# A change to a kernel

A Trainium2 kernel in raw Bass. Each change is traced through the code before it is run; then its result is given, and at the end why.

## The inputs

From the reference program:

~~~python
D_MODEL = 1024
BATCH = 1
SEQ = 512
DEPTH = 1
GRID_W = 64
CTX_LEN = 256
RET_HEADS = 4
RET_DK = D_MODEL // RET_HEADS
RET_DV = 2 * D_MODEL // RET_HEADS
RET_CHUNK = 128
DIFF_DH = 64
DIFF_HEADS = D_MODEL // (2 * DIFF_DH)
DIFF_DV = 2 * DIFF_DH
Q_BLOCK = 128
N_EXPERTS = 32
TOP_K = 4
D_FF = D_MODEL
SWIGLU_LIMIT = 7.0
SWIGLU_ALPHA = 1.702
MOE_BLOCK = 128
ROPE_BASE = 10000.0
EPS = 1e-6
RET_QK_W = RET_HEADS * RET_DK
RET_V_W = RET_HEADS * RET_DV
DIFF_QK_W = DIFF_HEADS * 2 * DIFF_DH
DIFF_V_W = DIFF_HEADS * DIFF_DV
IN_SPLITS = (RET_QK_W, RET_QK_W, RET_V_W, RET_V_W, DIFF_QK_W, DIFF_QK_W, DIFF_V_W, D_MODEL, D_MODEL)
IN_COLS = sum(IN_SPLITS)
kernel_name = "hybrid_retention_diffattn_moe_dit_block"
_drawn_inputs = setup_inputs
def setup_inputs(seed: int = 0) -> dict:
    key = jax.random.key(seed)
    ks = jax.random.split(key, 32)
    f32 = jnp.float32
    nrm = lambda k, shape, s: jax.random.normal(k, shape, f32) * s
    decay_base = jnp.asarray(np.log(2.0 ** (5 + np.arange(RET_HEADS)) - 1.0), f32)
    return {
        "x": nrm(ks[0], (BATCH, SEQ, D_MODEL), 1.0),
        "c": nrm(ks[1], (BATCH, D_MODEL), 1.0),
        "ctx": nrm(ks[2], (BATCH, CTX_LEN, D_MODEL), 1.0),
        "c_ctx": nrm(ks[3], (D_MODEL,), 1.0),
        "norm1_g": 1.0 + nrm(ks[4], (DEPTH, D_MODEL), 0.1),
        "norm2_g": 1.0 + nrm(ks[5], (DEPTH, D_MODEL), 0.1),
        "w_mod": nrm(ks[6], (DEPTH, D_MODEL, 6 * D_MODEL), 0.5 * D_MODEL ** -0.5),
        "b_mod": nrm(ks[7], (DEPTH, 6 * D_MODEL), 0.02),
        "w_in": nrm(ks[8], (DEPTH, D_MODEL, IN_COLS), D_MODEL ** -0.5),
        "ret_decay_logit": decay_base[None, None, :] + nrm(ks[9], (DEPTH, 2, RET_HEADS), 0.1),
        "ret_norm_g": 1.0 + nrm(ks[10], (DEPTH, RET_HEADS, RET_DV), 0.1),
        "diff_q_norm_g": 1.0 + nrm(ks[11], (DEPTH, DIFF_DH), 0.1),
        "diff_k_norm_g": 1.0 + nrm(ks[12], (DEPTH, DIFF_DH), 0.1),
        "diff_lambda": nrm(ks[13], (DEPTH, 4, DIFF_DH), 0.1),
        "diff_norm_g": 1.0 + nrm(ks[14], (DEPTH, DIFF_DV), 0.1),
        "w_br_ret": nrm(ks[15], (DEPTH, RET_V_W, D_MODEL), RET_V_W ** -0.5),
        "w_br_diff": nrm(ks[16], (DEPTH, DIFF_V_W, D_MODEL), DIFF_V_W ** -0.5),
        "w_out": nrm(ks[17], (DEPTH, D_MODEL, D_MODEL), D_MODEL ** -0.5),
        "router_w": nrm(ks[18], (DEPTH, D_MODEL, N_EXPERTS), D_MODEL ** -0.5),
        "router_b": nrm(ks[19], (DEPTH, N_EXPERTS), 0.01),
        "exp_w1": nrm(ks[20], (DEPTH, N_EXPERTS, D_MODEL, 2 * D_FF), D_MODEL ** -0.5),
        "exp_b1": nrm(ks[21], (DEPTH, N_EXPERTS, 2 * D_FF), 0.02),
        "exp_w2": nrm(ks[22], (DEPTH, N_EXPERTS, D_FF, D_MODEL), D_FF ** -0.5),
        "exp_b2": nrm(ks[23], (DEPTH, N_EXPERTS, D_MODEL), 0.02),
    }
def setup_inputs(seed=0):
    import zlib
    import numpy as np
    out = dict(_drawn_inputs(seed))
    spreads = {}
    factors = {'ret_norm_g': 3.147,
     'diff_q_norm_g': 5.822,
     'diff_k_norm_g': 6.012,
     'diff_lambda': 8.0,
     'diff_norm_g': 2.776,
     'router_b': 4.099,
     'exp_b1': 8.0,
     'exp_b2': 8.0}
    for name, (base, spread) in spreads.items():
        noise = np.random.default_rng([zlib.crc32(name.encode()), seed]).standard_normal(out[name].shape)
        drawn = base * np.exp(spread * noise) if base else spread * noise
        out[name] = __import__('jax').numpy.asarray(drawn.astype(out[name].dtype))
    for name, factor in factors.items():
        out[name] = (out[name] * factor).astype(out[name].dtype)
    return out
~~~

## The kernel

This version passes the check below. Parts that the changes do not touch are left out, as marked.

~~~python
from contextlib import ExitStack
import concourse.bass as bass
from concourse import mybir
F32 = mybir.dt.float32
F32R = mybir.dt.float32r
BF16 = mybir.dt.bfloat16
I32 = mybir.dt.int32
U32 = mybir.dt.uint32
ALU = mybir.AluOpType
ACT = mybir.ActivationFunctionType
AX = mybir.AxisListType
P = 128
D = 1024
KC = D // P
L = 512
LT = L // P
C = 256
CT = C // P
T = L + C
TT = T // P
COL = 512
KH = 4
NRAW = 4
NSPL = 2
ERAW = 6
ESPL = 4
RET_HEADS = 4
DK = D // RET_HEADS
DV = 2 * D // RET_HEADS
GRID_W = 64
GRID_H = L // GRID_W
DH = 64
HG = 4
GROUPS = 2
N_EXPERTS = 32
TOP_K = 4
LIMIT = 7.0
ALPHA = 1.702
EPS = 1e-6
LAMBDA_INIT = 0.2
MAX_BLOCKS = L * TOP_K // P - 1 + N_EXPERTS
OVER = MAX_BLOCKS - N_EXPERTS
ITEMS = MAX_BLOCKS + 1
RQ, RK, RV, RG, DQ, DKK, DVV, GA, GB = 0, 1024, 2048, 4096, 6144, 7168, 8192, 9216, 10240
MOD0, MOD_N = 0, 24
RET0, RET_N = 24, 8
# ... lines 47 to 51 left out
C_ID = 0
C_TRI = C_ID + P
C_WIN = C_TRI + P
WIN = 2 * L - P
C_ROPE_R = C_WIN + WIN
C_ROPE_D = C_ROPE_R + 2 * GRID_H + 2 * GRID_W
C_IOTA = C_ROPE_D + LT * 2 * DH
C_TOK = C_IOTA + N_EXPERTS
C_THR = C_TOK + LT
C_CODE = C_THR + 1
C_EXP = C_CODE + 1
C_EYE3 = C_EXP + 1
N_CONST = C_EYE3 + N_EXPERTS
A_WORDS = 17920
A_X, A_BMOD, A_SQ = 0, 6144, 12288
A_RAWQK = 0
A_QT, A_KT, A_V, A_GATE, A_DEC, A_TMP = 3072, 4096, 5632, 8704, 10752, 12288
A_ACC = A_WORDS - 4096
A_PROB = 0
A_AT = 3072
A_OY, A_DV, A_DQT, A_DKT = 4608, 5632, 8704, 10752
A_ACC2 = 0
A_XN = 4096
A_GFB, A_GAB, A_A2B, A_SH2B = 8192, 9216, 10240, 11264
A_H2T = 0
A_HT = 12288
A_BIAS = 14336
A_BSRC, A_BR = 10240, 1024
A_TX = 13824
A_GAP = 13312
A_RT = 15872
A_EW = 10240
A_XG, A_Y, A_GS, A_LS, A_TH, A_AC = 0, 1024, 2048, 2560, 3072, 9216
def at(i, per, k):
    return i * per + k
class Steps:
    def __init__(self, eng, sem, base=0):
        self.eng, self.sem, self.base, self.k = eng, sem, base, 0
    def did(self, ins):
        ins.then_inc(self.sem, 1)
        self.k += 1
    def wait(self):
        self.eng.wait_ge(self.sem, self.base + self.k)
def build(nc, a, scratch):
    mod_d, h2_d, list_d, acc_d, accr_d = scratch
    ctx = ExitStack()
    with ctx:
        def sb(name, shape, dt=F32):
            return ctx.enter_context(nc.sbuf_tensor(name, shape, dt))
        def sem(name):
            return ctx.enter_context(nc.semaphore(name))
        cst = sb("cst", [P, N_CONST])
        raw = sb("raw", [P, NRAW, KH, COL])
        whi = sb("whi", [P, NSPL, KH, COL], F32R)
        wlo = sb("wlo", [P, NSPL, KH, COL], F32R)
        hhi = sb("hhi", [P, KC, T], F32R)
# ... lines 108 to 110 left out
        ar = sb("ar", [P, A_WORDS])
        cc = sb("cc", [P, KC, 2])
        ct = sb("ct", [P, KC, 2])
        mcols = sb("mcols", [P, 5, KC])
        ones = sb("ones", [P, 16])
        ss = sb("ss", [P, 16])
        sm = sb("sm", [P, 16])
        rs = sb("rs", [P, 16])
# ... lines 119 to 123 left out
        lam = sb("lam", [P, 8])
        nmx = sb("nmx", [P, 2, 2])
        den = sb("den", [P, 2, 2])
        rd = sb("rd", [P, 2, 2])
        sel = sb("sel", [P, P], BF16)
        small = sb("small", [P, 32])
        def F(off, *shape):
            n = 1
            for s in shape:
                n *= s
            v = ar[:, off:off + n]
            if len(shape) == 1:
                return v
            names = "abc"[:len(shape)]
            return v.rearrange("p (%s) -> p %s" % (" ".join(names), " ".join(names)),
                               **{names[k]: shape[k] for k in range(len(shape) - 1)})
        ps = ctx.enter_context(nc.psum_tensor("ps", [P, 8, 512], F32))
# ... lines 141 to 148 left out
        mod_stored = sem("mod_stored")
        mod_cols = sem("mod_cols")
# ... lines 151 to 163 left out
        mod_rows = sem("mod_rows")
# ... lines 165 to 169 left out
        h_lo = sem("h_lo")
        mod_vec = sem("mod_vec")
        pre_done = sem("pre_done")
        r_head = sem("r_head")
        r_exp = sem("r_exp")
        r_arg = sem("r_arg")
        r_step = sem("r_step")
# ... lines 177 to 214 left out
        ov_done = sem("ov_done")
        ob_out = sem("ob_out")
        ob_sum = sem("ob_sum")
        ob_rstd = sem("ob_rstd")
        yd_done = sem("yd_done")
# ... lines 220 to 290 left out
        def R(*shape):
            n = 1
            for x in shape:
                n *= x
            rt[0] += n
            assert rt[0] <= A_WORDS
            return F(rt[0] - n, *shape)
# ... lines 298 to 314 left out
        def act_gate(act, hi, used, base, done):
            per = 0
            for cg in range(2):
                hi(base, per, 0, 2 * cg + 2)
                hi(base, per, 0, 2 * cg + 3)
                used(base, per, 0, 2 * cg + 1)
                for f in range(4):
                    c = 4 * cg + f
                    if c >= 2:
                        act.wait_ge(gg_out, done + c - 1)
                    act.activation(F(A_TMP if base == GA0 else A_OY, 2, 512)[:, c % 2, :], ps[:, c, :],
                                   ACT.Tanh, scale=0.5).then_inc(gg_tanh, 1)
        def bias_thirds(dve, tl, bias):
            V = nc.vector
# ... lines 329 to 346 left out
        def dve_gate(dve, lo, base, done):
            V = nc.vector
# ... lines 349 to 367 left out
        def _(sp):
            def load(src, base, per, i, j, cols=COL):
                m = base - RET0 + j - NRAW + 1
                if base == MOD0:
                    if j >= NRAW:
                        sp.wait_ge(mod_used, j - NRAW + 1)
                elif isinstance(i, int) and per * i + base - RET0 + j < NRAW:
                    sp.wait_ge(mod_used, MOD_N - NRAW + j + 1)
                else:
                    sp.wait_ge(hi_made, at(i, per, m))
                    sp.wait_ge(lo_made, at(i, per, m))
                dst = raw[:, j % NRAW, :, :]
                if cols != COL:
                    dst = dst.rearrange("p k (s n) -> p (k s) n", n=cols)
                sp.dma_start(dst, src).then_inc(raw_loaded[j % NRAW], 16)
            def rows(w, r0, c0, n=COL):
                return w[r0:r0 + KH * P, c0:c0 + n].rearrange("(k p) n -> p k n", p=P)
            w_in, w_mod = a["w_in"], a["w_mod"]
# ... lines 386 to 390 left out
            for j in range(NRAW, MOD_N):
                load(rows(w_mod, (j % 2) * KH * P, (j // 2) * COL), MOD0, 0, 0, j)
            def ret_head(h, js):
                for j in js:
                    if j < 2:
                        load(w_in[:, bass.ds(h * DK + (RQ, RK)[j], DK)].rearrange("(k p) n -> p k n", p=P),
                             RET0, RET_N, h, j, cols=DK)
                    elif j < 6:
                        c0 = RV if j < 4 else RG
                        load(w_in[(j % 2) * KH * P:(j % 2 + 1) * KH * P, bass.ds(h * DV + c0, DV)].rearrange(
                            "(k p) n -> p k n", p=P), RET0, RET_N, h, j)
                    else:
                        load(a["w_br_ret"][bass.ds(h * DV, DV), (j - 6) * COL:(j - 5) * COL].rearrange(
                            "(k p) n -> p k n", p=P), RET0, RET_N, h, j)
            ret_head(0, range(NRAW))
            sp.wait_ge(mod_rows, 12)
            sp.dma_start(mod_d, F(A_BMOD, 6 * D)[0:2, :]).then_inc(mod_stored, 16)
            sp.wait_ge(mod_stored, 16)
            for k, (r, c0) in enumerate([(0, 0), (0, D), (1, 0), (1, D)]):
                sp.dma_start(mcols[:, k, :], mod_d[r, c0:c0 + D].rearrange("(k p) -> p k", p=P),
                             allow_slow_non_contiguous=True).then_inc(mod_cols, 16)
            ret_head(0, range(NRAW, RET_N))
            with sp.Fori(1, RET_HEADS) as h:
                ret_head(h, range(RET_N))
            for j in range(4):
                load(rows(w_in, (j % 2) * KH * P, GA + (j // 2) * COL), GA0, 0, 0, j)
            def diff_group(g, js):
                for j in js:
                    if j < 6:
                        c0 = (DQ, DKK, DVV)[j // 2]
                        load(w_in[(j % 2) * KH * P:(j % 2 + 1) * KH * P, bass.ds(g * COL + c0, COL)].rearrange(
                            "(k p) n -> p k n", p=P), DIFF0, DIFF_N, g, j)
                    else:
                        load(a["w_br_diff"][bass.ds(g * COL, COL), (j - 6) * COL:(j - 5) * COL].rearrange(
                            "(k p) n -> p k n", p=P), DIFF0, DIFF_N, g, j)
# ... lines 426 to 434 left out
            sp.wait_ge(gg_out, 16)
            for t in range(LT):
                sp.dma_start(F(A_XN, LT, D)[:, t, :], a["x"][t * P:(t + 1) * P, :]).then_inc(x_again, 16)
            for off, src in ((A_GFB, mod_d[0:1, 5 * D:6 * D]), (A_GAB, mod_d[0:1, 2 * D:3 * D]),
                             (A_A2B, mod_d[0:1, 4 * D:5 * D]), (A_SH2B, mod_d[0:1, 3 * D:4 * D]),
                             (A_HT, a["norm2_g"])):
                sp.dma_start(F(off, D), src.broadcast_to((P, D))).then_inc(vec2, 16)
            sp.wait_ge(m_lo, KC)
            sp.dma_start(rw[:, :, :], a["router_w"].rearrange("(k p) n -> p k n", p=P)).then_inc(vec2, 16)
            sp.dma_start(rb[:, :], a["router_b"].broadcast_to((P, N_EXPERTS))).then_inc(vec2, 16)
            W1COL = (0, 2, 1, 3)
            def moe_block(e, i, j):
# ... lines 447 to 532 left out
            def hold():
                pool.sem_inc(pool_tick, 1)
            def rstd(src, n, mean, st, out=None, m0=0):
                hold()
                st.did(pool.tensor_scalar(sm[:, m0:m0 + n], src, 1.0 / mean, EPS, ALU.mult, ALU.add))
                st.wait()
                return pool.tensor_tensor(out=rs[:, 0:n] if out is None else out, in0=sm[:, m0:m0 + n],
                                          in1=half[:, 0:n], op=ALU.pow)
# ... lines 541 to 578 left out
            def gather():
                pool.indirect_dma_start(F(A_XG, D), None, h2_d,
                                        bass.IndirectOffsetOnAxis(ap=nxt[:, 0:1], axis=0)).then_inc(gathered, 16)
# ... lines 582 to 617 left out
        def _(act):
            def hi(base, per, i, j):
                s = j % NRAW
                if not (isinstance(i, int) and per * i + base + j - RET0 < NSPL):
                    act.wait_ge(w_used, at(i, per, base - RET0 + j - NSPL + 1))
                act.wait_ge(raw_loaded[s], at(i, 16 * per // NRAW, 16 * (base // NRAW + j // NRAW + 1)))
                act.activation(whi[:, j % NSPL, :, :], raw[:, s, :, :], ACT.Copy).then_inc(hi_made, 1)
            act.wait_ge(s_cvec, 32)
            act.activation(ct[:, :, :], cc[:, :, :], ACT.Tanh, scale=0.5).then_inc(c_tanh, 1)
            act.wait_ge(r_arg, 1)
            act.activation(lgt[:, 1, :], lgt[:, 0, :], ACT.Exp).then_inc(r_exp, 1)
            act.activation(lam[:, 2:4], lam[:, 0:2], ACT.Exp).then_inc(r_exp, 1)
            for t in range(TT):
                act.wait_ge(s_x, 16 * TT)
                if t:
                    act.wait_ge(x_sq, t)
                act.activation(F(A_SQ, D), F(A_X, TT, D)[:, t, :], ACT.Square,
                               accum_out=ss[:, t:t + 1]).then_inc(x_sq, 1)
            act.wait_ge(mod_vec, 1)
            for k in range(KC):
                act.wait_ge(h_turned, k + 1)
                act.activation(hhi[:, k, 0:L], ps[:, 2 * (k % 4), :], ACT.Identity,
                               bias=mcols[:, 0, k:k + 1], scale=mcols[:, 1, k:k + 1]).then_inc(h_hi, 1)
                act.activation(hhi[:, k, L:T], ps[:, 2 * (k % 4) + 1, 0:C], ACT.Identity,
                               bias=mcols[:, 2, k:k + 1], scale=mcols[:, 3, k:k + 1]).then_inc(h_hi, 1)
            hi(RET0, RET_N, 0, 0)
            hi(RET0, RET_N, 0, 1)
            def used(base, per, i, j):
                act.wait_ge(w_used, at(i, per, base - RET0 + j + 1))
            with act.Fori(0, RET_HEADS) as h:
                B = (RET0, RET_N, h)
                act.wait_ge(r_head, at(h, 3, 3))
                act.activation(F(A_DEC, 1536)[:, 0:WIN], F(A_DEC, 1536)[:, 0:WIN], ACT.Exp).then_inc(r_exp, 1)
                act.activation(F(A_DEC, 1536)[:, WIN:WIN + 640], cst[:, C_WIN + 256:C_WIN + WIN], ACT.Exp,
                               scale=hs[:, 0:1], bias=hs[:, 2:3]).then_inc(r_exp, 1)
                act.activation(F(A_TMP, 1024)[:, 0:640], cst[:, C_WIN + 256:C_WIN + WIN], ACT.Exp,
                               scale=hs[:, 1:2], bias=hs[:, 3:4]).then_inc(r_exp, 1)
                hi(*B, 2)
                hi(*B, 3)
                used(*B, 1)
                rawqk = F(A_RAWQK, 4, L)
                for f in range(4):
                    act.activation(rawqk[:, f, :], ps[:, f, :], ACT.Copy,
                                   scale=DK ** -0.5 if f < 2 else 1.0).then_inc(qk_out, 1)
                act.activation(F(A_KT, 2, T)[:, :, L:T], ps[:, 4, :].rearrange("p (c n) -> p c n", c=2),
                               ACT.Copy).then_inc(qk_out, 1)
# ... lines 664 to 690 left out
            with act.Fori(0, GROUPS) as g:
                B = (DIFF0, DIFF_N, g)
# ... lines 693 to 695 left out
                def tile_out(n, bank):
                    act.activation(rawt[:, n % TT, :], ps[:, bank, :], ACT.Copy).then_inc(q_raw, 1)
# ... lines 698 to 723 left out
                NU = LT * HG
                def softmax(u):
                    act.wait_ge(mx_done, at(g, NU, u + 1))
                    for s in range(2):
                        act.activation(F(A_PROB, 2, 2, T)[:, u % 2, s, :],
                                       psf[:, (u % 2) * 1536 + s * T:(u % 2) * 1536 + (s + 1) * T],
                                       ACT.Exp, bias=nmx[:, u % 2, s:s + 1], scale=DH ** -0.5,
                                       accum_out=den[:, u % 2, s:s + 1]).then_inc(p_done, 1)
                def turned_out(u):
                    act.wait_ge(at_turned, at(g, NU, u + 1))
                    act.activation(F(A_AT, 2, T)[:, u % 2, :], psf[:, (u % 2) * 1536:(u % 2) * 1536 + T],
                                   ACT.Copy).then_inc(at_out, 1)
                def y_high(qt):
                    act.wait_ge(yd_turned, at(g, LT, qt + 1))
                    act.activation(yhi[:, :, qt * P:(qt + 1) * P],
                                   ps[:, 6 + qt % 2, :].rearrange("p (c n) -> p c n", c=HG),
                                   ACT.Identity, scale=dng[:, 0:1]).then_inc(yd_hi, 1)
                softmax(0)
                for u in range(NU):
                    turned_out(u)
                    if u + 1 < NU:
                        softmax(u + 1)
                    if u % HG == 2 and u > HG:
                        y_high(u // HG - 1)
                y_high(LT - 1)
                hi(*B, 8)
                hi(*B, 9)
            act_gate(act, hi, used, GB0, 8)
            for c in range(KC):
                act.wait_ge(m_sum, c + 1)
                act.activation(hhi[:, c, 0:L], F(A_ACC, KC, L)[:, c, :], ACT.Copy, scale=0.5).then_inc(m_hi, 1)
            for j in range(2, 4):
                hi(OUT0, 0, 0, j)
            for t in range(LT):
# ... lines 758 to 760 left out
                act.activation(F(A_ACC2, D), F(A_XN, LT, D)[:, t, :], ACT.Square,
                               accum_out=ss[:, t:t + 1]).then_inc(n2_sq, 1)
            act.wait_ge(n2_sq, LT)
            for t in range(LT):
# ... lines 765 to 772 left out
            def hi_e(i, j):
                if isinstance(i, int):
                    act.wait_ge(w_used, MOE0 - RET0)
                else:
                    act.wait_ge(e_used, at(i, MOE_N, j - ESPL + 1))
                act.wait_ge(e_loaded[j % ERAW], at(i, 16 * MOE_N // ERAW, 16 * (j // ERAW + 1)))
                act.activation(e_whi[j % ESPL], e_raw[j % ERAW], ACT.Copy).then_inc(e_hi, 1)
            xthi = yhi[:, 0:2, :].rearrange("p a (k n) -> p (a k) n", n=P)
            acthi = ylo[:, 0:2, :].rearrange("p a (k n) -> p (a k) n", n=P)
            def x_high(n):
                for q in range(2):
                    act.wait_ge(xt_turned, n + q)
                    act.activation(xthi[:, 4 * q:4 * q + 4, :], ps[:, q, :].rearrange("p (c n) -> p c n", c=4),
                                   ACT.Copy).then_inc(xt_hi, 1)
# ... lines 787 to 794 left out
                    def tanh(hf):
                        act.wait_ge(glu_min, at(i, 2, hf + 1))
                        act.activation(F(A_TH, COL), F(A_GS, COL), ACT.Tanh, scale=0.5 * ALPHA).then_inc(glu_tanh, 1)
                    def act_high(hf):
                        act.wait_ge(act_turned, at(i, 2, hf + 1))
                        act.activation(acthi[:, 4 * hf:4 * hf + 4, :],
                                       ps[:, 2 * hf, :].rearrange("p (c n) -> p c n", c=4),
                                       ACT.Copy, scale=0.5).then_inc(act_hi, 1)
# ... lines 803 to 820 left out
        def _(dve):
            V = nc.vector
            st = Steps(dve, dve_pre)
            def lo(base, per, i, j):
                s = j % NRAW
                dve.wait_ge(hi_made, at(i, per, base - RET0 + j + 1))
                dve.wait_ge(raw_loaded[s], at(i, 16 * per // NRAW, 16 * (base // NRAW + j // NRAW + 1)))
                V.tensor_tensor(wlo[:, j % NSPL, :, :], raw[:, s, :, :], whi[:, j % NSPL, :, :].bitcast(F32),
                                ALU.subtract).then_inc(lo_made, 1)
            def branch_ready(base, per, i, done, f):
                if f % 4 == 3:
                    dve.wait_ge(w_used, at(i, per, base - RET0 + 6 + f // 4 + 1))
                else:
                    dve.wait_ge(done, at(i, 6, f // 4 * 3 + f % 4 + 1))
# ... lines 835 to 878 left out
            dve.wait_ge(s_const, 16)
            dve.wait_ge(s_bmod, 16)
            bm = F(A_BMOD, 12, COL)
            for c in range(12):
                dve.wait_ge(mod_used, 2 * c + 2)
                V.tensor_tensor(bm[0:2, c, :], ps[0:2, c % 8, :], bm[0:2, c, :], ALU.add).then_inc(mod_rows, 1)
            dve.wait_ge(x_rstd, 1)
            for t in range(TT):
                V.tensor_scalar(F(A_X, TT, D)[:, t, :], F(A_X, TT, D)[:, t, :], rs[:, t:t + 1], None,
                                ALU.mult).then_inc(x_normed, 1)
            dve.wait_ge(mod_cols, 64)
            st.did(V.scalar_tensor_tensor(out=mcols[:, 1, :], in0=mcols[:, 1, :], scalar=1.0, in1=mcols[:, 4, :],
                                          op0=ALU.add, op1=ALU.mult))
            V.scalar_tensor_tensor(out=mcols[:, 3, :], in0=mcols[:, 3, :], scalar=1.0, in1=mcols[:, 4, :],
                                   op0=ALU.add, op1=ALU.mult).then_inc(mod_vec, 1)
            dve.wait_ge(mod_vec, 1)
            tm = F(A_SQ, 2, COL)
            for k in range(KC):
                for s, (n0, n1) in enumerate(((0, L), (L, T))):
                    dve.wait_ge(h_hi, 2 * k + s + 1)
                    if k:
                        dve.wait_ge(h_lo, 2 * (k - 1) + s + 1)
                    st.did(V.tensor_scalar(tm[:, s, 0:n1 - n0], ps[:, 2 * (k % 4) + s, 0:n1 - n0],
                                           mcols[:, 2 * s + 1, k:k + 1], mcols[:, 2 * s, k:k + 1], ALU.mult, ALU.add))
                    st.wait()
                    V.tensor_tensor(hlo[:, k, n0:n1], tm[:, s, 0:n1 - n0], hhi[:, k, n0:n1].bitcast(F32),
                                    ALU.subtract).then_inc(h_lo, 1)
            acc = F(A_ACC, KC, L)
            st.did(V.memset(acc[:, 0:KC, :], 0.0))
            dve.wait_ge(h_lo, 2 * KC)
            st.wait()
            lo(RET0, RET_N, 0, 0)
            RS = 7
            with dve.Fori(0, RET_HEADS) as h:
                B = (RET0, RET_N, h)
                sr = Steps(dve, r_step, h * RS)
# ... lines 915 to 985 left out
            with dve.Fori(0, GROUPS) as g:
                B = (DIFF0, DIFF_N, g)
                NQ = LT + TT
                NU = LT * HG
                DS = 8 * 7 + 2 * 2 + 4 * NU + 2 * LT
                sd = Steps(dve, d_step, g * DS)
                lo(*B, 1)
                lo(*B, 2)
                lo(*B, 3)
                rawt = F(A_PROB, TT, 512)
                def norm_rope(n):
# ... lines 997 to 1002 left out
                    sd.did(V.tensor_tensor(sq[:, 2, :], r, r, ALU.mult))
                    sd.wait()
                    V.tensor_reduce(ss[:, 0:8], heads(sq[:, 2, :]), AX.X, ALU.add).then_inc(q_sum, 1)
                    sd.did(V.tensor_tensor(heads(r), heads(r), gqk[:, is_k, :].unsqueeze(1).broadcast_to((P, 8, DH)),
                                           ALU.mult))
                    sd.wait()
                    if t < LT:
                        tab = cst[:, C_ROPE_D + t * 2 * DH:C_ROPE_D + (t + 1) * 2 * DH]
# ... lines 1011 to 1021 left out
                        sd.did(V.tensor_tensor(r, sq[:, 0, :], sq[:, 1, :], ALU.add))
                        sd.wait()
                    dve.wait_ge(q_rstd, at(g, NQ, n + 1))
                    V.tensor_tensor(heads(r), heads(r), rs[:, 0:8].unsqueeze(2).broadcast_to((P, 8, DH)),
# ... lines 1026 to 1035 left out
                lo(*B, 7)
                def biggest(u):
                    dve.wait_ge(s_done, at(g, NU, u + 1))
                    s0 = (u % 2) * 1536
                    sd.did(V.tensor_reduce(nmx[:, u % 2, :], psf[:, s0:s0 + 2 * T].rearrange(
                        "p (s n) -> p s n", s=2), AX.X, ALU.max))
                    sd.wait()
                    V.tensor_scalar(nmx[:, u % 2, :], nmx[:, u % 2, :], -(DH ** -0.5), None, ALU.mult).then_inc(mx_done, 1)
                def combine(u):
                    pr = F(A_PROB, 2, 2, T)[:, u % 2]
                    dve.wait_ge(p_done, at(g, 2 * NU, 2 * u + 2))
                    sd.did(V.reciprocal(rd[:, u % 2, :], den[:, u % 2, :]))
                    sd.wait()
                    sd.did(V.tensor_tensor(rd[:, u % 2, 1:2], rd[:, u % 2, 1:2], lam[:, 5:6], ALU.mult))
                    sd.wait()
                    sd.did(V.tensor_scalar(pr[:, 1, :], pr[:, 1, :], rd[:, u % 2, 1:2], None, ALU.mult))
                    sd.wait()
                    V.scalar_tensor_tensor(out=pr[:, 0, :], in0=pr[:, 0, :], scalar=rd[:, u % 2, 0:1], in1=pr[:, 1, :],
                                           op0=ALU.mult, op1=ALU.add).then_inc(a_done, 1)
                def out_tile(qt):
                    ob = F(A_OY, 2, 512)
                    heads = lambda v: v.rearrange("p (g d) -> p g d", d=2 * DH)
                    dve.wait_ge(ov_done, at(g, NU, HG * qt + HG))
                    sd.did(V.tensor_copy(ob[:, 0, :], ps[:, 6 + qt % 2, :]))
                    sd.wait()
                    if qt:
                        dve.wait_ge(yd_turned, at(g, LT, qt))
                    sd.did(V.tensor_tensor(ob[:, 1, :], ob[:, 0, :], ob[:, 0, :], ALU.mult))
                    sd.wait()
                    V.tensor_reduce(ss[:, 8:12], heads(ob[:, 1, :]), AX.X, ALU.add).then_inc(ob_sum, 1)
                    dve.wait_ge(ob_rstd, at(g, LT, qt + 1))
                    V.tensor_tensor(heads(ob[:, 1, :]), heads(ob[:, 0, :]),
                                    rs[:, 8:12].unsqueeze(2).broadcast_to((P, HG, 2 * DH)), ALU.mult).then_inc(yd_done, 1)
                def y_low(qt):
                    dve.wait_ge(yd_hi, at(g, LT, qt + 1))
                    cols = lambda v: v[:, :, qt * P:(qt + 1) * P]
                    V.scalar_tensor_tensor(out=cols(ylo), in0=ps[:, 6 + qt % 2, :].rearrange("p (c n) -> p c n", c=HG),
                                           scalar=dng[:, 0:1], in1=cols(yhi).bitcast(F32), op0=ALU.mult,
                                           op1=ALU.subtract).then_inc(yd_lo, 1)
                for u in range(NU):
                    biggest(u)
                    combine(u)
                    if u % HG == 1 and u > HG:
                        out_tile(u // HG - 1)
                    if u % HG == 3 and u > HG:
                        y_low(u // HG - 1)
                out_tile(LT - 1)
                y_low(LT - 1)
                dve.wait_ge(acc_zeroed, 1)
# ... lines 1085 to 1196 left out
            def x_low(n):
                for q in range(2):
                    dve.wait_ge(xt_hi, n + q)
                    V.tensor_tensor(xtlo[:, 4 * q:4 * q + 4, :], ps[:, q, :].rearrange("p (c n) -> p c n", c=4),
                                    xthi[:, 4 * q:4 * q + 4, :].bitcast(F32), ALU.subtract).then_inc(xt_lo, 1)
            def lo_e(i, j):
                dve.wait_ge(e_hi, at(i, MOE_N, j + 1))
                dve.wait_ge(e_loaded[j % ERAW], at(i, 16 * MOE_N // ERAW, 16 * (j // ERAW + 1)))
                V.tensor_tensor(e_wlo[j % ESPL], e_raw[j % ERAW], e_whi[j % ESPL].bitcast(F32),
                                ALU.subtract).then_inc(e_lo, 1)
# ... lines 1207 to 1211 left out
            MS = 4
# ... lines 1213 to 1215 left out
                    def used(j):
                        dve.wait_ge(e_used, at(i, MOE_N, j + 1))
                    def glu(hf):
                        used(4 * hf + 1)
                        V.tensor_scalar(F(A_GS, COL), ps[:, 2 + 2 * hf, :], LIMIT, None, ALU.min).then_inc(glu_min, 1)
                    def activate(hf):
                        used(4 * hf + 3)
                        ms.did(V.tensor_scalar(F(A_LS, COL), ps[:, 3 + 2 * hf, :], -LIMIT, LIMIT, ALU.max, ALU.min))
                        dve.wait_ge(glu_tanh, at(i, 2, hf + 1))
                        ms.did(V.scalar_tensor_tensor(out=F(A_GS, COL), in0=F(A_TH, COL), scalar=1.0, in1=F(A_GS, COL),
                                                      op0=ALU.add, op1=ALU.mult))
                        ms.wait()
                        V.scalar_tensor_tensor(out=F(A_AC, 2, COL)[:, hf, :], in0=F(A_LS, COL), scalar=1.0,
                                               in1=F(A_GS, COL), op0=ALU.add, op1=ALU.mult).then_inc(act_done, 1)
                    def act_low(hf):
                        dve.wait_ge(act_hi, at(i, 2, hf + 1))
                        V.scalar_tensor_tensor(out=actlo[:, 4 * hf:4 * hf + 4, :],
                                               in0=ps[:, 2 * hf, :].rearrange("p (c n) -> p c n", c=4), scalar=0.5,
                                               in1=acthi[:, 4 * hf:4 * hf + 4, :].bitcast(F32), op0=ALU.mult,
                                               op1=ALU.subtract).then_inc(act_lo, 1)
# ... lines 1236 to 1263 left out
        def _(pe):
            def mm(out, lhsT, rhs, start, stop, skip=False):
                return pe.matmul(out, lhsT, rhs, start=start, stop=stop, skip_group_check=skip)
            def split_ready(base, per, i, j):
                pe.wait_ge(lo_made, at(i, per, base - RET0 + j + 1))
# ... lines 1269 to 1285 left out
            def branch(base, per, i, done, ready):
                for jj in range(2):
                    j = 6 + jj
                    split_ready(base, per, i, j)
                    for f in range(4):
                        c = 4 * jj + f
                        ready(c)
                        for kq in range(KH):
# ... lines 1294 to 1298 left out
                            last = mm(o, wl, yhi[:, kq, :], False, kq == KH - 1)
                        last.then_inc(done if f < 3 else w_used, 1)
            def gates(base, ready):
                for cg in range(2):
# ... lines 1303 to 1315 left out
                                last = mm(o, wl, hhi[:, kk, 0:L], False, kk == KC - 1)
                        last.then_inc(w_used, 1)
            pe.wait_ge(c_silu, 1)
            for c in range(12):
                for kh in range(2):
                    j = 2 * c + kh
                    pe.wait_ge(raw_loaded[j % NRAW], 16 * (j // NRAW + 1))
                    if c >= 8 and kh == 0:
                        pe.wait_ge(mod_rows, c - 7)
                    for kq in range(KH):
                        kk = KH * kh + kq
                        last = mm(ps[0:2, c % 8, :], ct[:, kk, :], raw[:, j % NRAW, kq, :], kk == 0, kk == KC - 1)
                    last.then_inc(mod_used, 1)
            pe.wait_ge(s_const, 16)
            pe.wait_ge(x_normed, TT)
            pe.wait_ge(mod_rows, 12)
            for k in range(KC):
                if k >= 4:
                    pe.wait_ge(h_lo, 2 * (k - 4) + 2)
                for t in range(TT):
                    o = ps[:, 2 * (k % 4) + t // LT, (t % LT) * P:(t % LT + 1) * P]
                    last = pe.transpose(o, F(A_X, TT, D)[:, t, k * P:(k + 1) * P], ident)
                last.then_inc(h_turned, 1)
            pe.wait_ge(h_lo, 2 * KC)
            with pe.Fori(0, RET_HEADS) as h:
                B = (RET0, RET_N, h)
                for s in range(2):
# ... lines 1343 to 1359 left out
                def v_ready(t):
                    if t == 3:
                        pe.wait_ge(qk_out, at(h, 5, 1))
                    elif t > 3:
                        pe.wait_ge(qk_out, at(h, 5, t - 2))
                proj_tokens(*B, 2, TT, lambda t: (5 + t) % 8, v_ready)
                def g_ready(t):
                    if t < 2:
                        pe.wait_ge(qk_out, at(h, 5, 4 + t))
                    else:
                        pe.wait_ge(v_out, at(h, TT, t - 1))
# ... lines 1371 to 1400 left out
            with pe.Fori(0, GROUPS) as g:
                B = (DIFF0, DIFF_N, g)
                NQ, NU = LT + TT, LT * HG
                pe.wait_ge(gg_out, 8)
                proj_tokens(*B, 0, LT, lambda t: t)
                def k_ready(t):
                    if t >= 4:
                        pe.wait_ge(q_raw, at(g, NQ, t - 3))
                proj_tokens(*B, 2, TT, lambda t: (4 + t) % 8, k_ready)
                def turn(n):
                    pe.wait_ge(q_ready, at(g, NQ, n + 1))
                    if n % NQ >= 2:
                        pe.wait_ge(q_out, at(g, NQ, n - 1))
                    for c in range(HG):
                        last = pe.transpose(ps[:, 2 + (n % 2), c * P:(c + 1) * P],
                                            F(A_PROB, TT, 512)[:, n % TT, c * P:(c + 1) * P], ident)
                    last.then_inc(q_turned, 1)
# ... lines 1418 to 1420 left out
                def dv_ready(t):
                    pe.wait_ge(q_raw, at(g, NQ, LT + t + 1))
# ... lines 1423 to 1442 left out
                def turn_probs(u):
                    pe.wait_ge(a_done, at(g, NU, u + 1))
                    s0 = (u % 2) * 1536
                    for m in range(TT):
                        last = pe.transpose(psf[:, s0 + m * P:s0 + (m + 1) * P],
                                            F(A_PROB, 2, 2, T)[:, u % 2, 0, m * P:(m + 1) * P], ident)
                    last.then_inc(at_turned, 1)
                def values(u):
                    qt, c = u // HG, u % HG
                    pe.wait_ge(at_out, at(g, NU, u + 1))
                    for m in range(TT):
                        last = mm(ps[:, 6 + qt % 2, c * P:(c + 1) * P], F(A_AT, 2, T)[:, u % 2, m * P:(m + 1) * P],
                                  vv[:, m, c * P:(c + 1) * P], m == 0, m == TT - 1)
                    last.then_inc(ov_done, 1)
                def turn_y(qt):
                    pe.wait_ge(yd_done, at(g, LT, qt + 1))
                    for c in range(HG):
                        last = pe.transpose(ps[:, 6 + qt % 2, c * P:(c + 1) * P],
                                            F(A_OY, 2, 512)[:, 1, c * P:(c + 1) * P], ident)
                    last.then_inc(yd_turned, 1)
# ... lines 1463 to 1466 left out
                for u in range(NU):
                    turn_probs(u)
                    if u >= 1:
                        if (u - 1) % HG == 0 and u - 1 >= 2 * HG:
                            pe.wait_ge(yd_lo, at(g, LT, (u - 1) // HG - 1))
                        values(u - 1)
                    if u % HG == 2 and u > HG:
                        turn_y(u // HG - 1)
                    if u + 2 < NU:
                        pe.wait_ge(at_out, at(g, NU, u + 1))
                        scores(u + 2)
                values(NU - 1)
# ... lines 1479 to 1530 left out
            def turn_x():
                for q in range(2):
                    for c in range(4):
                        k = 4 * q + c
                        last = pe.transpose(ps[:, q, c * P:(c + 1) * P], F(A_XG, D)[:, k * P:(k + 1) * P], ident)
                    last.then_inc(xt_turned, 1)
# ... lines 1537 to 1576 left out
                    def turn_act(hf):
                        pe.wait_ge(act_done, at(i, 2, hf + 1))
                        for c in range(4):
                            last = pe.transpose(ps[:, 2 * hf, c * P:(c + 1) * P],
                                                F(A_AC, 2, COL)[:, hf, c * P:(c + 1) * P], ident)
                        last.then_inc(act_turned, 1)
# ... lines 1583 to 1596 left out
_INS = {
# ... lines 1598 to 1611 left out
    def angles(half, pos):
        inv = np.float32(10000.0) ** (-np.arange(half, dtype=np.float32) / np.float32(half))
        return pos.astype(np.float32)[None, :] * inv.astype(np.float32)[:, None]
# ... lines 1615 to 1637 left out
def kernel(**inputs):
# ... lines 1639 to 1643 left out
    for name, shape in _INS.items():
        arrays[f"in_{name}"] = np.ascontiguousarray(np.asarray(inputs[name]).reshape(shape))
        aps[name] = nc.dram_tensor(f"in_{name}", shape, F32, kind="ExternalInput").ap()
    arrays["in_consts"] = constants(np)
    aps["consts"] = nc.dram_tensor("in_consts", (P, N_CONST), F32, kind="ExternalInput").ap()
    aps["out"] = nc.dram_tensor("out_x", (L, D), F32, kind="ExternalOutput").ap()
    scratch = (
        nc.dram_tensor("mod_rows_d", (2, 6 * D), F32, kind="Internal").ap(),
        nc.dram_tensor("h2_d", (L + P, D), F32, kind="Internal").ap(),
        nc.dram_tensor("list_d", (L * N_EXPERTS, 2), I32, kind="Internal").ap(),
        nc.dram_tensor("acc_d", (L + P, D), F32, kind="Internal").ap(),
        nc.dram_tensor("accr_d", (P, 4096), F32, kind="Internal").ap(),
# ... lines 1656 to 1660 left out
~~~

## The check

Each version is built for the chip and then run in the instruction-level simulator with its race detector on. The run must end, and the outputs must be finite and agree with the reference within bounds. A version can fail by a data race, a semaphore race, a deadlock, NaN or inf, wrong values, a read of memory that it has not written, or a refusal by the build. The simulator fills memory that was never written with NaN and refuses most reads of bytes that still belong to an earlier tile.

## Change 1, to the kernel above

~~~diff
--- before.py
+++ after.py
@@ -82,6 +82,10 @@
 A_RT = 15872
 A_EW = 10240
 A_XG, A_Y, A_GS, A_LS, A_TH, A_AC = 0, 1024, 2048, 2560, 3072, 9216
+MOD_A = 2 * D // COL
+MOD_BEFORE = {3: (4, 5, 6), 4: (7,), 5: (8,), 6: (9,), 7: (10,)}
+def mod_bank(c):
+    return c if c < MOD_A else 6 + c % 2
 def at(i, per, k):
     return i * per + k
 class Steps:
@@ -124,7 +128,9 @@
         lam = sb("lam", [P, 8])
         nmx = sb("nmx", [P, 2, 2])
         den = sb("den", [P, 2, 2])
-        rd = sb("rd", [P, 2, 2])
+        rd = sb("rd", [P, 2, HG, 2])
+        ratio = sb("ratio", [P, 2, 1])
+        yscale = sb("yscale", [P, HG])
         sel = sb("sel", [P, P], BF16)
         small = sb("small", [P, 32])
         def F(off, *shape):
@@ -402,14 +408,7 @@
                     else:
                         load(a["w_br_ret"][bass.ds(h * DV, DV), (j - 6) * COL:(j - 5) * COL].rearrange(
                             "(k p) n -> p k n", p=P), RET0, RET_N, h, j)
-            ret_head(0, range(NRAW))
-            sp.wait_ge(mod_rows, 12)
-            sp.dma_start(mod_d, F(A_BMOD, 6 * D)[0:2, :]).then_inc(mod_stored, 16)
-            sp.wait_ge(mod_stored, 16)
-            for k, (r, c0) in enumerate([(0, 0), (0, D), (1, 0), (1, D)]):
-                sp.dma_start(mcols[:, k, :], mod_d[r, c0:c0 + D].rearrange("(k p) -> p k", p=P),
-                             allow_slow_non_contiguous=True).then_inc(mod_cols, 16)
-            ret_head(0, range(NRAW, RET_N))
+            ret_head(0, range(RET_N))
             with sp.Fori(1, RET_HEADS) as h:
                 ret_head(h, range(RET_N))
             for j in range(4):
@@ -435,6 +434,7 @@
             sp.wait_ge(gg_out, 16)
             for t in range(LT):
                 sp.dma_start(F(A_XN, LT, D)[:, t, :], a["x"][t * P:(t + 1) * P, :]).then_inc(x_again, 16)
+            sp.wait_ge(mod_stored, 32)
             for off, src in ((A_GFB, mod_d[0:1, 5 * D:6 * D]), (A_GAB, mod_d[0:1, 2 * D:3 * D]),
                              (A_A2B, mod_d[0:1, 4 * D:5 * D]), (A_SH2B, mod_d[0:1, 3 * D:4 * D]),
                              (A_HT, a["norm2_g"])):
@@ -633,13 +633,21 @@
                     act.wait_ge(x_sq, t)
                 act.activation(F(A_SQ, D), F(A_X, TT, D)[:, t, :], ACT.Square,
                                accum_out=ss[:, t:t + 1]).then_inc(x_sq, 1)
+            act.wait_ge(mod_rows, MOD_A)
+            act.dma_start(mod_d[:, 0:2 * D], F(A_BMOD, 6 * D)[0:2, 0:2 * D]).then_inc(mod_stored, 16)
+            act.wait_ge(mod_stored, 16)
+            for k, (r, c0) in enumerate([(0, 0), (0, D), (1, 0), (1, D)]):
+                act.dma_start(mcols[:, k, :], mod_d[r, c0:c0 + D].rearrange("(k p) -> p k", p=P),
+                              allow_slow_non_contiguous=True).then_inc(mod_cols, 16)
             act.wait_ge(mod_vec, 1)
             for k in range(KC):
                 act.wait_ge(h_turned, k + 1)
-                act.activation(hhi[:, k, 0:L], ps[:, 2 * (k % 4), :], ACT.Identity,
+                act.activation(hhi[:, k, 0:L], ps[:, 2 * (k % 3), :], ACT.Identity,
                                bias=mcols[:, 0, k:k + 1], scale=mcols[:, 1, k:k + 1]).then_inc(h_hi, 1)
-                act.activation(hhi[:, k, L:T], ps[:, 2 * (k % 4) + 1, 0:C], ACT.Identity,
+                act.activation(hhi[:, k, L:T], ps[:, 2 * (k % 3) + 1, 0:C], ACT.Identity,
                                bias=mcols[:, 2, k:k + 1], scale=mcols[:, 3, k:k + 1]).then_inc(h_hi, 1)
+            act.wait_ge(mod_rows, 12)
+            act.dma_start(mod_d[:, 2 * D:6 * D], F(A_BMOD, 6 * D)[0:2, 2 * D:6 * D]).then_inc(mod_stored, 16)
             hi(RET0, RET_N, 0, 0)
             hi(RET0, RET_N, 0, 1)
             def used(base, per, i, j):
@@ -733,6 +741,12 @@
                     act.wait_ge(at_turned, at(g, NU, u + 1))
                     act.activation(F(A_AT, 2, T)[:, u % 2, :], psf[:, (u % 2) * 1536:(u % 2) * 1536 + T],
                                    ACT.Copy).then_inc(at_out, 1)
+                def out_squares(qt):
+                    act.wait_ge(ov_done, at(g, NU, HG * qt + HG))
+                    for c in range(HG):
+                        ins = act.activation(F(A_OY, 2, 512)[:, 0, c * P:(c + 1) * P], ps[:, 6 + qt % 2, c * P:(c + 1) * P],
+                                             ACT.Square, scale=rd[:, qt % 2, c, 0:1], accum_out=ss[:, 8 + c:9 + c])
+                    ins.then_inc(ob_sum, 1)
                 def y_high(qt):
                     act.wait_ge(yd_turned, at(g, LT, qt + 1))
                     act.activation(yhi[:, :, qt * P:(qt + 1) * P],
@@ -743,8 +757,11 @@
                     turned_out(u)
                     if u + 1 < NU:
                         softmax(u + 1)
-                    if u % HG == 2 and u > HG:
+                    if u % HG == 0 and u:
+                        out_squares(u // HG - 1)
+                    if u % HG == 3 and u > HG:
                         y_high(u // HG - 1)
+                out_squares(LT - 1)
                 y_high(LT - 1)
                 hi(*B, 8)
                 hi(*B, 9)
@@ -879,9 +896,11 @@
             dve.wait_ge(s_const, 16)
             dve.wait_ge(s_bmod, 16)
             bm = F(A_BMOD, 12, COL)
-            for c in range(12):
+            def mod_row(c):
                 dve.wait_ge(mod_used, 2 * c + 2)
-                V.tensor_tensor(bm[0:2, c, :], ps[0:2, c % 8, :], bm[0:2, c, :], ALU.add).then_inc(mod_rows, 1)
+                V.tensor_tensor(bm[0:2, c, :], ps[0:2, mod_bank(c), :], bm[0:2, c, :], ALU.add).then_inc(mod_rows, 1)
+            for c in range(MOD_A):
+                mod_row(c)
             dve.wait_ge(x_rstd, 1)
             for t in range(TT):
                 V.tensor_scalar(F(A_X, TT, D)[:, t, :], F(A_X, TT, D)[:, t, :], rs[:, t:t + 1], None,
@@ -894,20 +913,25 @@
             dve.wait_ge(mod_vec, 1)
             tm = F(A_SQ, 2, COL)
             for k in range(KC):
+                if k >= 3:
+                    for c in MOD_BEFORE[k]:
+                        mod_row(c)
                 for s, (n0, n1) in enumerate(((0, L), (L, T))):
                     dve.wait_ge(h_hi, 2 * k + s + 1)
                     if k:
                         dve.wait_ge(h_lo, 2 * (k - 1) + s + 1)
-                    st.did(V.tensor_scalar(tm[:, s, 0:n1 - n0], ps[:, 2 * (k % 4) + s, 0:n1 - n0],
+                    st.did(V.tensor_scalar(tm[:, s, 0:n1 - n0], ps[:, 2 * (k % 3) + s, 0:n1 - n0],
                                            mcols[:, 2 * s + 1, k:k + 1], mcols[:, 2 * s, k:k + 1], ALU.mult, ALU.add))
                     st.wait()
                     V.tensor_tensor(hlo[:, k, n0:n1], tm[:, s, 0:n1 - n0], hhi[:, k, n0:n1].bitcast(F32),
                                     ALU.subtract).then_inc(h_lo, 1)
+            mod_row(11)
             acc = F(A_ACC, KC, L)
             st.did(V.memset(acc[:, 0:KC, :], 0.0))
             dve.wait_ge(h_lo, 2 * KC)
             st.wait()
             lo(RET0, RET_N, 0, 0)
+            dve.wait_ge(mod_stored, 32)
             RS = 7
             with dve.Fori(0, RET_HEADS) as h:
                 B = (RET0, RET_N, h)
@@ -987,7 +1011,7 @@
                 B = (DIFF0, DIFF_N, g)
                 NQ = LT + TT
                 NU = LT * HG
-                DS = 8 * 7 + 2 * 2 + 4 * NU + 2 * LT
+                DS = 8 * 7 + 2 * 2 + 3 * NU + LT
                 sd = Steps(dve, d_step, g * DS)
                 lo(*B, 1)
                 lo(*B, 2)
@@ -1043,42 +1067,41 @@
                     V.tensor_scalar(nmx[:, u % 2, :], nmx[:, u % 2, :], -(DH ** -0.5), None, ALU.mult).then_inc(mx_done, 1)
                 def combine(u):
                     pr = F(A_PROB, 2, 2, T)[:, u % 2]
+                    r = rd[:, u // HG % 2, u % HG, :]
                     dve.wait_ge(p_done, at(g, 2 * NU, 2 * u + 2))
-                    sd.did(V.reciprocal(rd[:, u % 2, :], den[:, u % 2, :]))
+                    sd.did(V.reciprocal(r, den[:, u % 2, :]))
                     sd.wait()
-                    sd.did(V.tensor_tensor(rd[:, u % 2, 1:2], rd[:, u % 2, 1:2], lam[:, 5:6], ALU.mult))
+                    sd.did(V.scalar_tensor_tensor(out=ratio[:, u % 2, :], in0=r[:, 1:2], scalar=den[:, u % 2, 0:1],
+                                                  in1=lam[:, 5:6], op0=ALU.mult, op1=ALU.mult))
                     sd.wait()
-                    sd.did(V.tensor_scalar(pr[:, 1, :], pr[:, 1, :], rd[:, u % 2, 1:2], None, ALU.mult))
-                    sd.wait()
-                    V.scalar_tensor_tensor(out=pr[:, 0, :], in0=pr[:, 0, :], scalar=rd[:, u % 2, 0:1], in1=pr[:, 1, :],
+                    V.scalar_tensor_tensor(out=pr[:, 0, :], in0=pr[:, 1, :], scalar=ratio[:, u % 2, :], in1=pr[:, 0, :],
                                            op0=ALU.mult, op1=ALU.add).then_inc(a_done, 1)
                 def out_tile(qt):
-                    ob = F(A_OY, 2, 512)
                     heads = lambda v: v.rearrange("p (g d) -> p g d", d=2 * DH)
-                    dve.wait_ge(ov_done, at(g, NU, HG * qt + HG))
-                    sd.did(V.tensor_copy(ob[:, 0, :], ps[:, 6 + qt % 2, :]))
-                    sd.wait()
+                    dve.wait_ge(ob_rstd, at(g, LT, qt + 1))
                     if qt:
                         dve.wait_ge(yd_turned, at(g, LT, qt))
-                    sd.did(V.tensor_tensor(ob[:, 1, :], ob[:, 0, :], ob[:, 0, :], ALU.mult))
+                    sd.did(V.tensor_tensor(yscale[:, :], rs[:, 8:12], rd[:, qt % 2, :, 0:1].rearrange("p g o -> p (g o)"),
+                                           ALU.mult))
                     sd.wait()
-                    V.tensor_reduce(ss[:, 8:12], heads(ob[:, 1, :]), AX.X, ALU.add).then_inc(ob_sum, 1)
-                    dve.wait_ge(ob_rstd, at(g, LT, qt + 1))
-                    V.tensor_tensor(heads(ob[:, 1, :]), heads(ob[:, 0, :]),
-                                    rs[:, 8:12].unsqueeze(2).broadcast_to((P, HG, 2 * DH)), ALU.mult).then_inc(yd_done, 1)
+                    V.tensor_tensor(heads(F(A_OY, 2, 512)[:, 1, :]), heads(ps[:, 6 + qt % 2, :]),
+                                    yscale[:, :].unsqueeze(2).broadcast_to((P, HG, 2 * DH)), ALU.mult).then_inc(yd_done, 1)
                 def y_low(qt):
                     dve.wait_ge(yd_hi, at(g, LT, qt + 1))
                     cols = lambda v: v[:, :, qt * P:(qt + 1) * P]
                     V.scalar_tensor_tensor(out=cols(ylo), in0=ps[:, 6 + qt % 2, :].rearrange("p (c n) -> p c n", c=HG),
                                            scalar=dng[:, 0:1], in1=cols(yhi).bitcast(F32), op0=ALU.mult,
                                            op1=ALU.subtract).then_inc(yd_lo, 1)
+                biggest(0)
                 for u in range(NU):
-                    biggest(u)
+                    if u + 1 < NU:
+                        biggest(u + 1)
                     combine(u)
-                    if u % HG == 1 and u > HG:
+                    if u % HG == 2 and u > HG:
                         out_tile(u // HG - 1)
-                    if u % HG == 3 and u > HG:
-                        y_low(u // HG - 1)
+                    if u % HG == 0 and u > HG:
+                        y_low(u // HG - 2)
+                y_low(LT - 2)
                 out_tile(LT - 1)
                 y_low(LT - 1)
                 dve.wait_ge(acc_zeroed, 1)
@@ -1316,26 +1339,32 @@
                                 last = mm(o, wl, hhi[:, kk, 0:L], False, kk == KC - 1)
                         last.then_inc(w_used, 1)
             pe.wait_ge(c_silu, 1)
-            for c in range(12):
+            def mod_product(c):
                 for kh in range(2):
                     j = 2 * c + kh
                     pe.wait_ge(raw_loaded[j % NRAW], 16 * (j // NRAW + 1))
-                    if c >= 8 and kh == 0:
-                        pe.wait_ge(mod_rows, c - 7)
+                    if c >= MOD_A + 2 and kh == 0:
+                        pe.wait_ge(mod_rows, c - 1)
                     for kq in range(KH):
                         kk = KH * kh + kq
-                        last = mm(ps[0:2, c % 8, :], ct[:, kk, :], raw[:, j % NRAW, kq, :], kk == 0, kk == KC - 1)
+                        last = mm(ps[0:2, mod_bank(c), :], ct[:, kk, :], raw[:, j % NRAW, kq, :], kk == 0, kk == KC - 1)
                     last.then_inc(mod_used, 1)
+            for c in range(MOD_A):
+                mod_product(c)
             pe.wait_ge(s_const, 16)
             pe.wait_ge(x_normed, TT)
-            pe.wait_ge(mod_rows, 12)
+            pe.wait_ge(mod_rows, MOD_A)
             for k in range(KC):
-                if k >= 4:
-                    pe.wait_ge(h_lo, 2 * (k - 4) + 2)
+                if k >= 3:
+                    for c in MOD_BEFORE[k]:
+                        mod_product(c)
+                    pe.wait_ge(h_lo, 2 * (k - 3) + 2)
                 for t in range(TT):
-                    o = ps[:, 2 * (k % 4) + t // LT, (t % LT) * P:(t % LT + 1) * P]
+                    o = ps[:, 2 * (k % 3) + t // LT, (t % LT) * P:(t % LT + 1) * P]
                     last = pe.transpose(o, F(A_X, TT, D)[:, t, k * P:(k + 1) * P], ident)
                 last.then_inc(h_turned, 1)
+            mod_product(11)
+            pe.wait_ge(mod_rows, 12)
             pe.wait_ge(h_lo, 2 * KC)
             with pe.Fori(0, RET_HEADS) as h:
                 B = (RET0, RET_N, h)
@@ -1470,7 +1499,7 @@
                         if (u - 1) % HG == 0 and u - 1 >= 2 * HG:
                             pe.wait_ge(yd_lo, at(g, LT, (u - 1) // HG - 1))
                         values(u - 1)
-                    if u % HG == 2 and u > HG:
+                    if u % HG == 3 and u > HG:
                         turn_y(u // HG - 1)
                     if u + 2 < NU:
                         pe.wait_ge(at_out, at(g, NU, u + 1))
~~~

### Trace

1. Hunks in order.
 - Constants: `MOD_A` = 4, `MOD_BEFORE`, `mod_bank`.
 - Buffers: `rd` becomes [P,2,HG,2]; `ratio` and `yscale` are new.
 - SP: the mod_d store and the mcols loads leave; `mod_stored` ≥ 32 is added before the vec2 reads.
 - ACT: takes two stores and four mcols loads; the h banks become `2 * (k % 3)`.
 - ACT: new `out_squares`, with `y_high` one trip later.
 - DVE: `mod_row` is split over the k loop; a `mod_stored` wait is added; `DS` is changed.
 - DVE: new `combine` and `out_tile`; `biggest` runs one unit ahead; `y_low` is later.
 - PE: `mod_product` is interleaved with the transposes; `turn_y` is one trip later.

2. Does the mod pipeline keep its banks apart? Products 0 to 3 use banks 0 to 3, and the first transposes follow `pe.wait_ge(mod_rows, MOD_A)`. Transposes for k = 0, 1, 2 take banks 0-1, 2-3, 4-5, so banks 6 and 7 are left to c ≥ 4. At k = 3, c = 4 goes to bank 6 and c = 5 to bank 7. Then c = 6 to bank 6 waits `mod_rows` ≥ 5, which is row 4 read. c = 7 waits ≥ 6 (row 5, bank 7), and c = 11 waits ≥ 10 (row 9, bank 7). Each wait names exactly the previous reader of the bank. Transposes k = 3 reuse banks 0-1 after `h_lo` ≥ 2, and k = 7 (bank 2) after `h_lo` ≥ 10, which is k = 4. The DVE reads follow `h_hi`, so ACT has left those banks too.

3. Can that interleaving lock up? DVE finishes k = 0..2, which need only transposes 0..2, then runs rows 4, 5, 6. PE issues products 4 and 5 with no `mod_rows` wait, needs row 4 for product 6, then transposes k = 3. DVE at k = 3 waits `h_hi` after its rows. At k = 7, PE needs `mod_rows` ≥ 9 for c = 10; row 8 was done before DVE's k = 5. Product 11 needs row 9, done before DVE's k = 6. DVE does row 11 after its last `h_lo`, which does not need product 11.
 The SP loads wait only `mod_used`, which PE keeps raising. Head 0's first loads wait for 21 to 24, reached after product 11. The loads of x and the constants are not in the printed SP tail after the mod loop, and the lines before it are left out; nothing printed makes them depend on later products. No cycle.

4. Are the moved DMAs ordered? ACT waits `mod_rows` ≥ 4, stores columns 0:2D, waits `mod_stored` ≥ 16, then loads mcols, all four inside columns 0:2D. The DMA page of the Trainium skill says only the completion semaphore orders a read after a store; that wait is present. The second store is issued later, after `mod_rows` ≥ 12, so no early increments from it can satisfy the first wait of 16. Its columns 2D:6D are disjoint from the mcols loads. SP waits 32 before reading them.
 DVE's `mod_cols` ≥ 64 precedes `mod_vec`, on which ACT waits; ACT issued those loads beforehand. This closes.

5. Who overwrites A_BMOD (6144 to 12288) while the second store still reads it? Before, `mod_cols` carried that order. The unread half is 8192 to 12288, overlapped by A_V, A_GATE and A_DEC in the head loop. DVE now has `dve.wait_ge(mod_stored, 32)` before the loop. ACT's A_DEC write waits `r_head` ≥ 3; the incrementing lines, and the Pool lines of this phase, are left out. What is printed before the loop, `acc` at 13824 and `tm` at 12288 to 13312, lies outside. No printed access overlaps the store.

6. Is the new algebra equal? Before: p0/den0 + p1·lam5/den1. Now ratio = r1·den0·lam5 and the row is p0 + p1·ratio, which is the old row times den0. `out_squares` squares x·rd0, so the sum of squares matches the old one, and `yscale` = rs·rd0 restores the value. All factors agree. `combine` waits after the reciprocal and after `ratio`, so the DVE page's warning about a `[P,1]` scalar read stale is met.

7. `DS`: `biggest` makes 1 step and `combine` 2, hence 3·NU; `out_tile` makes one, hence LT. The norm terms are untouched. The count agrees.

8. Deadlock in the attention loop? PE's trip u issues turn_probs(u), values(u-1), scores(u+2).
 - u = 0: biggest(0) then biggest(1) need scores 0 and 1. The lines before PE's loop are left out, but `scores(u + 2)` in the loop implies that both come earlier. Then combine(0) needs softmax(0), which needs biggest(0).
 - u = 4: biggest(5) needs scores(5), made on PE's trip 3 after turned_out(3). ACT's out_squares(0) needs `ov_done` 4, which is values(3) on PE's trip 4 after turn_probs(4), fed by combine(4); combine(4) needs softmax(4), which precedes out_squares on ACT.
 - u = 6 to 9: out_tile(0) on DVE's trip 6, turn_y(0) on PE's trip 7, y_high(0) on ACT's trip 7, y_low(0) on DVE's trip 8. PE's values(8) on trip 9 needs `yd_lo` 1, already produced on trip 8 behind combine(8).
 - u = 12, 13: y_low(1) on trip 12 frees values(12) on trip 13.
 - End: turn_y(2) on trip 15, then y_high(2) and y_low(2); values(15) lets out_squares(3) go, then out_tile(3). The turn_y(3) line is left out.
 All edges point backward.

9. Does running `biggest` early overwrite `nmx` or `den`? biggest(u+1) writes slot (u+1)%2, last read by softmax(u-1). scores(u+1) waited `at_out` ≥ u, from turned_out(u-1), which follows `p_done` of that softmax. softmax(u+2) overwrites `den` after biggest(u+2), which is behind combine(u) on DVE. The score regions are banks 0-2 and 3-5, so biggest(u+1) and softmax(u) read different banks.

10. With `ob_sum` now raised by ACT, the old DVE order that protected `rs[:, 8:12]` and `ss[:, 8:12]` is gone. Could out_squares(1) overwrite sums Pool still reads, or let Pool rewrite `rs` before out_tile(0) has read it? out_squares(1) waits `ov_done` 8, from values(7) on PE's trip 8, after turn_y(0) on trip 7, which waited `yd_done` 1; out_tile(0) had then read `rs`, itself after `ob_rstd` 1. The same holds for qt = 3 through turn_y(2) on trip 15.
 Only the fourth Square increments. ACT is strict FIFO by the PSUM page of the Trainium skill, and `mod_vec` likewise covers the two preceding mcols writes on DVE.

11. `rd` is written before ACT reads it: combine, `a_done`, `at_turned`, `at_out`, `ov_done`. rd[0] is rewritten at u = 8, after out_tile(0) on trip 6. Banks 6/7: ACT squares, then DVE reads after `ob_rstd`, then PE writes after `yd_done`; values of the other parity go to the other bank. A_OY row 1 is rewritten after `yd_turned` ≥ qt; row 0 is reused by the gate only after `yd_turned` of the last tile.

12. Operands: `out_tile`'s second op has a single PSUM input; Square from PSUM with a [P,1] scale and `accum_out` is a legal form. `rearrange("p g o -> p (g o)")` merges a size-one dim with step 2 in g, still expressible as one [2,4] pattern. Growth is some 72 bytes per partition.

13. Weighing: no fault is found. The riskiest access is Pool's `rs[:, 8:12]` against out_tile, closed by `turn_y` before `values` on PE's queue; the second A_BMOD store is closed by `dve.wait_ge(mod_stored, 32)` as far as printed. The forecast is a pass, with residual doubt about unseen Pool lines.

Verdict before the run: it passes the check (chance of passing: 80 in 100).

### Result

The version passed the check.

## Why change 1 passed

A near version failed with a data race:

~~~text
RaceCondition: Single-core race (core 0)
WRITE(ar) without proper synchronization with prior op READ(ar) that updates mod_stored to 32, but this WRITE only waited on mod_stored >= 16. The prior op is SDMA packets on HWDGE queue of Activation (qActDynamicHW) engines 0,1 (#5 on engine 0).
Prior Instruction I-1124 : ACT DMACopy wait:S[mod_rows]>=12 out=[dt.float32@mod_rows_d_set+2048:[[6144, 2], [1, 4096]]] in=[dt.float32@ar_set+8192:[[17920, 2], [1, 4096]]] queue=qActDynamicHW mode=Copy oob_is_err=True cce_op=AluOpType.bypass single_packet=False ant_dge_precooked=True  update:S[mod_stored]+=16
[cut]
~~~

From that version to this one:

~~~diff
--- before.py
+++ after.py
@@ -932,4 +932,5 @@
             st.wait()
             lo(RET0, RET_N, 0, 0)
+            dve.wait_ge(mod_stored, 32)
             RS = 7
             with dve.Fori(0, RET_HEADS) as h:
~~~

The easiest place to break is the second store, `act.dma_start(mod_d[:, 2 * D:6 * D], F(A_BMOD, 6 * D)[0:2, 2 * D:6 * D])`. It reads words 8192 to 12288 of `ar` on two partitions. The head loop reuses those words: A_V ends at 8704, A_GATE spans 8704 to 10752 and A_DEC spans 10752 to 12288.

In the old code SP waited for the single whole store (`sp.wait_ge(mod_stored, 16)`) before it issued the mcols loads, and DVE waited `mod_cols` 64. That chain put the store before the loop. After the split, `mod_cols` orders only the first store, of columns 0:2D.

`dve.wait_ge(mod_stored, 32)` before DVE's head loop restores the order. The near version lacks just that line. Its message names the ACT DMACopy from `ar_set+8192` as the read, and says that the later write "only waited on mod_stored >= 16". The writing instruction is cut; likely it is a head-loop write reached through DVE.

The rule is that an engine's overwrite of a DMA's source must be ordered after the DMA's completion. The message applies it, and the Trainium skill's DMA page says that only the full increment shows completion. The first store ends before the second is issued, so 32 does mean that both are done.

On a chip. No chip run of this version is shown, and a pass in the simulator leaves that open.

The trace in hindsight. The forecast was right. Step 5 decided it, by naming the added wait at 32. The pass and the near run settle, for the simulator, its doubt over left-out head-loop writers; that step rested on left-out `r_head` and Pool lines. Steps 8 and 9 also leaned on unseen score lines and `turn_y(3)`.

False words:
- Step 3, "reached after product 11": `mod_used` 21 and 22 come with product 10; only 23 and 24 come with product 11.
- Step 5, "The unread half": 4096 of 6144 words, two thirds.
- Step 10, "the two preceding mcols writes": one precedes; the second write itself increments `mod_vec`.

To carry over. When one DMA store is split and the second part is issued later, check that the first reuse of its source buffer waits for the second part's completion count, since the old wait may now cover only the first part.
